# A change to a kernel

A Trainium2 kernel in Tile. Each change is traced through the code before it is run; then its result is given, and at the end why.

## The inputs

From the reference program:

~~~python
D_MODEL = 1024
BATCH = 1
SEQ = 256
DEPTH = 2
D_MIX = D_MODEL
D_RG = D_MIX // 2
RG_BLOCKS = 8
RG_BLOCK_W = D_RG // RG_BLOCKS
CONV_W = 4
RG_C = 8.0
GLA_HEADS = 4
GLA_VD = D_MIX - D_RG
GLA_KD = GLA_VD // 2
GLA_DK = GLA_KD // GLA_HEADS
GLA_DV = GLA_VD // GLA_HEADS
GLA_RANK = 16
GLA_TAU = 16.0
GLA_CHUNK = 64
D_IN = 2 * D_RG + 2 * GLA_KD + 2 * GLA_VD + GLA_RANK
D_FF = 2816
N_EXPERTS = 8
TOP_K = 2
N_DENSE = (DEPTH + 1) // 2
N_MOE = DEPTH // 2
EPS = 1e-6
DEPTH_2 = 1
GRID_W = 64
CTX_LEN = 256
HEAD_DIM = 64
A_HEADS = 4
R_HEADS = 4
R_DK = 64
R_DV = 128
A_QK = A_HEADS * 2 * HEAD_DIM
A_V = A_HEADS * 2 * HEAD_DIM
R_QK = R_HEADS * R_DK
R_V = R_HEADS * R_DV
D_IN_2 = 2 * A_QK + A_V + 2 * R_QK + 2 * R_V
D_MIX_2 = A_V + R_V
Q_BLOCK = 128
RET_CHUNK = 128
ROPE_BASE = 10000.0
N_EXPERTS_2 = 64
N_GROUPS = 8
TOPK_GROUPS = 4
TOP_K_2 = 8
D_EXPERT = D_MODEL // 4
D_SHARED = D_MODEL // 4
ROUTED_SCALE = 2.5
MOE_BLOCK = 128
NORM_EPS = 1e-6
_drawn_inputs = setup_inputs
def setup_inputs(seed=0):
    out = dict(first_inputs(seed))
    for name, value in second_inputs(seed + 1).items():
        if name != "x":
            out[name + "_2"] = value
    return out
def setup_inputs(seed=0):
    import zlib
    import numpy as np
    out = dict(_drawn_inputs(seed))
    spreads = {}
    factors = {'rg_ba': 31.975,
     'rg_bx': 6.36,
     'lambda_q2_2': 3.128,
     'lambda_k2_2': 8.0,
     'dattn_norm_g_2': 3.303,
     'ret_norm_g_2': 3.69}
    for name, (base, spread) in spreads.items():
        noise = np.random.default_rng([zlib.crc32(name.encode()), seed]).standard_normal(out[name].shape)
        drawn = base * np.exp(spread * noise) if base else spread * noise
        out[name] = __import__('jax').numpy.asarray(drawn.astype(out[name].dtype))
    for name, factor in factors.items():
        out[name] = (out[name] * factor).astype(out[name].dtype)
    return out
~~~

## The kernel

This version passes the check below. Parts that the changes do not touch are left out, as marked.

~~~python
import numpy as np
from contextlib import ExitStack
import concourse.bass as bass
import concourse.tile as tile
from concourse import mybir
F32 = mybir.dt.float32
F32R = mybir.dt.float32r
I32 = mybir.dt.int32
U32 = mybir.dt.uint32
AF = mybir.ActivationFunctionType
OP = mybir.AluOpType
AX = mybir.AxisListType
PSUM = bass.MemoryType.PSUM
EPS = 1e-6
BIG = 1.0e6
NBIG = 1.0e30
N1 = 8
N2 = 64
NU = 11
NSTAT = 2
NHEAVY = 8
RING = 7
NSPLIT = 4
MID = (5, 6)
PER2 = (0, 2, 1, 1, 1, 1, 1, 1, 1, 1, 1, 1)
EARLY2 = (3, 5)
FILL1 = (4, 4)
EARLY1 = (2, 4)
HALF2 = (5, 6)
AHEAD = 5
PER0 = (0, 0, 1, 1, 2, 1, 2, 2, 2, 1), (0, 0, 0, 0)
# ... lines 32 to 37 stand in the diff
def _cols():
    o = 0
    for name, n in (("c", 8), ("c2", 8), ("cc", 8), ("g1", 8), ("g2", 8), ("mix0", 8), ("ffn0", 8),
                    ("mix1", 8), ("ffn1", 8), ("cw0", 16), ("cw1", 16), ("cb0", 4), ("cb1", 4),
                    ("rb0", 8), ("rb1", 8), ("lam", 8), ("ret", 4), ("retb", 8), ("bg0", 2), ("bg1", 2),
                    ("gn0", 1), ("gn1", 1), ("dg", 1), ("rg", 1), ("rbias", 64)):
        PAR[name] = (o, o + n)
        o += n
    return o
NPAR = _cols()
CST = {}
def _ccols():
    o = 0
    for name, n in (("id", 128), ("tri", 128), ("ones", 128), ("iota", 128), ("causal", 64), ("lt8", 64),
                    ("sel", 384), ("pm", 4), ("cap", 64)):
        CST[name] = (o, o + n)
        o += n
    return o
NCST = _ccols()
def _consts():
    c = np.zeros((128, NCST), np.float32)
    def put(name, a):
        lo, hi = CST[name]
        c[:a.shape[0], lo:hi] = a
    p = np.arange(128, dtype=np.float32)
    put("id", np.eye(128))
    put("ones", np.ones((128, 128)))
    put("tri", (p[:, None] < p[None, :]).astype(np.float32))
    put("iota", np.broadcast_to(p[None], (128, 128)))
    put("causal", ((p[:, None] % 64) <= p[None, :64]).astype(np.float32))
    lt = (np.arange(8)[None, :] < np.arange(8)[:, None]).astype(np.float32)
    put("lt8", np.broadcast_to(lt.reshape(1, 64), (128, 64)))
    s = np.zeros((12, 12, 32), np.float32)
# ... lines 71 to 77 stand in the diff
    return c
def _consts2():
    p = np.arange(128, dtype=np.float32)
    rel = p[None, :] - p[:, None]
    one = np.ones((128, 1), np.float32)
    qi = np.concatenate([one[:64] * (p[None] + 1.0), one[64:] * (128.0 - p[None])])
    parts = [np.maximum(rel, 0.0), np.maximum(-rel, 0.0), (rel >= 0) * 0.125, (rel <= 0) * 0.125, qi]
    return np.concatenate(parts, 1).astype(np.float32)
def _rope():
    f32 = np.float32
    t = np.arange(256)
    rows = (t // 64).astype(f32)
    cols = (t % 64).astype(f32)
    inv = np.power(f32(10000.0), -np.arange(16, dtype=f32) / f32(16)).astype(f32)
    ang = np.stack([rows[:, None] * inv, cols[:, None] * inv], 1).astype(f32)
    c = np.cos(ang).astype(f32)
    s = np.sin(ang).astype(f32)
    cc = np.stack([c, c], 2).reshape(256, 64)
    ss = np.stack([-s, s], 2).reshape(256, 64)
    out = np.stack([np.tile(cc, (1, 4)), np.tile(ss, (1, 4))], 0)
    return np.ascontiguousarray(out.reshape(2, 2, 128, 256).transpose(2, 0, 1, 3).reshape(128, 1024))
def _tile_a(w, c0):
    return w[:, c0:c0 + 256].reshape(8, 128, 256).transpose(1, 0, 2).reshape(1, 128, 2048)
def _tile_b(w, c0):
    return w[:, c0:c0 + 512].reshape(2, 4, 128, 512).transpose(0, 2, 1, 3).reshape(2, 128, 2048)
def _units(w1, w3, w2):
    e, d, f = w1.shape
    u = f // 256
    out = np.empty((e, u, 3, 128, 2048), w1.dtype)
    o = out[:, :, :2].reshape(e, u, 2, 128, 4, 2, 256)
    o[..., 0, :] = w1.reshape(e, 2, 4, 128, u, 256).transpose(0, 4, 1, 3, 2, 5)
    o[..., 1, :] = w3.reshape(e, 2, 4, 128, u, 256).transpose(0, 4, 1, 3, 2, 5)
    out[:, :, :2] = o.reshape(e, u, 2, 128, 2048)
    out[:, :, 2] = w2.reshape(e, u, 2, 128, 1024).transpose(0, 1, 3, 2, 4).reshape(e, u, 128, 2048)
    return out.reshape(e * u * 3, 128, 2048)
def layout(I):
    I = {k: np.asarray(v) for k, v in I.items()}
    A = {}
    A["x"] = I["x"].reshape(256, 1024)
    A["xc"] = I["ctx_2"].reshape(256, 1024)
    def ada(w):
        out = []
        for k, n in ADA:
            c = w[:, 512 * k:512 * (k + n)].reshape(2 * n, 4 // n, 128, 512 * n)
            out.append(c.transpose(0, 2, 1, 3).reshape(2 * n, 128, 2048))
        return np.concatenate(out)
    A["wada"] = np.concatenate([ada(I["ada_w"][0]), ada(I["ada_w"][1]), ada(I["ada_w_2"][0])])
    A["bada"] = np.stack([I["ada_b"][0], I["ada_b"][1], I["ada_b_2"][0]]).reshape(3, 12, 512)
    dense = []
    for l in range(2):
        w = I["w_in"][l]
        dense += [_tile_a(w, 0), _tile_a(w, 256), _tile_a(w, 1024), _tile_a(w, 1280), _tile_b(w, 1536),
                  _tile_a(w, 512), _tile_a(w, 768), _tile_b(w, 2048)]
    for l in range(2):
        a, b = _tile_b(I["w_out"][l], 0), _tile_b(I["w_out"][l], 512)
        dense += [a[:1], b[:1], a[1:], b[1:]]
    w = I["w_in_2"][0]
    for c0 in (512, 768, 0, 256, 1024, 1280, 2048, 2304, 1792, 1536, 2560, 2816):
        dense.append(_tile_a(w, c0))
    a, b = _tile_b(I["w_out_2"][0], 0), _tile_b(I["w_out_2"][0], 512)
    dense += [a[:1], b[:1], a[1:], b[1:]]
    dense.append(_units(I["ffn_w1"], I["ffn_w3"], I["ffn_w2"]))
    dense.append(_units(I["shared_w1_2"], I["shared_w3_2"], I["shared_w2_2"]))
    A["wd"] = np.concatenate(dense)
    A["wm"] = _units(I["moe_w1"][0], I["moe_w3"][0], I["moe_w2"][0]).reshape(N1 * NU, 3, 128, 2048)
    A["we"] = _units(I["exp_w1_2"][0], I["exp_w3_2"][0], I["exp_w2_2"][0]).reshape(N2, 3, 128, 2048)
    A["wfl"] = np.stack([I["w_in"][l][:, 2560:2576].reshape(8, 128, 16).transpose(1, 0, 2).reshape(128, 128)
                         for l in range(2)])
    wab = np.zeros((2, 128, 2, 4, 128), I["rg_wa"].dtype)
    for l in range(2):
        for k, n in enumerate(("rg_wa", "rg_wx")):
            for b in range(8):
                r = (b % 2) * 64
                wab[l, r:r + 64, k, b // 2, r:r + 64] = I[n][l, b]
    A["wab"] = wab.reshape(2, 128, 1024)
    A["wg2"] = I["gla_wg2"]
    A["rw1"] = I["router_w"][0].reshape(8, 128, 8).transpose(1, 0, 2).reshape(128, 64)
    A["rw2"] = I["router_w_2"][0].reshape(8, 128, 64).transpose(1, 0, 2).reshape(128, 512)
    A["fg"] = np.stack([np.broadcast_to(I["final_g"], (128, 1024)),
                        np.broadcast_to(I["final_norm_g_2"], (128, 1024))])
    par = np.zeros((128, NPAR), np.float32)
    def put(name, a):
        lo, hi = PAR[name]
        par[:, lo:hi] = a
    def col(v, n):
        return v.reshape(n, 128).T
    put("c", col(I["c"], 8))
    put("c2", col(I["c_2"], 8))
    put("cc", col(I["c_ctx_2"], 8))
    put("g1", col(I["norm1_g_2"], 8))
    put("g2", col(I["norm2_g_2"], 8))
    for l in range(2):
        put("mix%d" % l, col(I["norm_mix_g"][l], 8))
        put("ffn%d" % l, col(I["norm_ffn_g"][l], 8))
        put("cw%d" % l, np.concatenate([col(I["rg_conv_w"][l, t], 4) for t in range(4)], 1))
        put("cb%d" % l, col(I["rg_conv_b"][l], 4))
        put("rb%d" % l, np.concatenate([col(I["rg_ba"][l], 4), col(I["rg_bx"][l], 4)], 1))
        put("bg%d" % l, col(I["gla_bg"][l], 2))
        put("gn%d" % l, I["gla_norm_g"][l].reshape(128, 1))
    put("lam", np.concatenate([col(I["rg_lambda"][0], 4), col(I["rg_lambda"][1], 4)], 1))
    rf, rb = I["ret_decay_fwd_2"].reshape(4), I["ret_decay_bwd_2"].reshape(4)
    put("ret", np.concatenate([np.broadcast_to(v[None], (64, 4)) for v in (rf, rb)]))
    put("dg", I["dattn_norm_g_2"].reshape(128, 1))
    put("rg", I["ret_norm_g_2"].reshape(128, 1))
    put("rbias", np.broadcast_to(I["router_bias_2"].reshape(1, 64), (128, 64)))
    put("retb", np.broadcast_to(np.concatenate([rf, rb])[None], (128, 8)))
# ... lines 184 to 196 left out
class Ring:
# ... lines 198 to 201 left out
    def add(self, srcs, split=True):
# ... lines 203 to 211 left out
    def ahead(self, n):
        while len(self.ready) + len(self.raw) + (self.half is not None) < n and self.at < len(self.order):
            self.load()
    def pull(self, eng=None):
        if self.half is not None:
            w, self.half = self.half, None
            self.gran.append(self.k.split(w[:, 1024:2048], eng))
# ... lines 219 to 222 left out
        if split:
            self.gran.append(self.k.split(w[:, 0:1024], eng))
# ... lines 225 to 227 left out
    def can_get(self):
        n = len(self.gran) + self.busy + (self.half is not None)
# ... lines 230 to 236 left out
    def early(self, n, raws, eng=None, hold=None):
        hold = self.hold if hold is None else hold
        while n > 0 and len(self.gran) + self.busy < NSPLIT and not hold:
            if self.half is None:
# ... lines 241 to 244 left out
            self.pull(eng)
            n -= len(self.gran) - k
    def get(self):
        while not self.raw:
            self.pull()
        return self.raw.pop(0)
    def granules(self, n, keep=False):
        while len(self.gran) < n or (len(self.gran) + self.busy < NSPLIT
                                     and (self.half is not None or self.ready or self.at < len(self.order))):
            if len(self.gran) >= n and (self.hold or self.half is None and len(self.raw) >= 3):
# ... lines 255 to 262 left out
class K:
    def __init__(self, ctx, tc, I, out, dbg=None, stop=None):
        self.ctx, self.tc, self.nc, self.I, self.out = ctx, tc, tc.nc, I, out
        self.dbg, self.stop = dbg or {}, stop
        nc = tc.nc
        self.V, self.S, self.G, self.T = nc.vector, nc.scalar, nc.gpsimd, nc.tensor
# ... lines 269 to 272 left out
    def pool(self, name, space=None):
        kw = dict(space=space) if space is not None else {}
# ... lines 275 to 284 left out
    def split(self, w, eng=None):
# ... lines 286 to 288 left out
        (eng or self.V).tensor_tensor(out=lo, in0=w, in1=hi.bitcast(F32), op=OP.subtract)
# ... lines 290 to 292 left out
    def mm3(self, out, x, w, start, stop):
        mm = self.T.matmul
        mm(out, x[0], w[0], start=start, stop=False, skip_group_check=True)
        mm(out, x[0], w[1], start=False, stop=False, skip_group_check=True)
        mm(out, x[1], w[0], start=False, stop=stop, skip_group_check=True)
    def fill(self, n=1, other=1):
        while self.fillers and (n > 0 and self.ring.can_get() if self.fillers[0][0] else other > 0):
            weights, f = self.fillers.pop(0)
            f()
            n -= weights
            other -= not weights
    def setup(self, pp):
        nc, sb, V, S = self.nc, self.sb, self.V, self.S
        I = self.I
        self.par = sb.tile([128, NPAR], F32, name="par")
        nc.scalar.dma_start(self.par, I["par"])
        lq = pp.tile([128, 4, 64], F32, name="lq")
        nc.scalar.dma_start(lq, I["lq"].rearrange("p (a b) -> p a b", a=4))
        self.x = sb.tile([128, 2, 1024], F32, name="x")
        nc.scalar.dma_start(self.x, I["x"].rearrange("(t p) d -> p t d", p=128))
        self.cst = sb.tile([128, NCST], F32, name="cst")
        nc.scalar.dma_start(self.cst, I["cst"])
        self.mhalf = sb.tile([128, 8], F32, name="mhalf")
        V.memset(self.mhalf, -0.5)
        self.cT = []
        for k, src in enumerate((("c",), ("c2", "cc"))):
            t = sb.tile([128, 8, 32], F32, name="cT%d" % k)
            a = sb.tile([128, 8 * len(src)], F32, name="cs%d" % k)
            for j, n in enumerate(src):
                S.activation(out=a[:, 8 * j:8 * j + 8], in_=self.p(n), func=AF.Silu)
                w = 32 // len(src)
                V.tensor_copy(t[:, :, j * w:(j + 1) * w],
                              a[:, 8 * j:8 * j + 8].unsqueeze(2).broadcast_to([128, 8, w]))
            self.cT.append(t)
        self.ident = self.c("id")
        self.ones = self.c("ones")
        n = 20
        lo = PAR["lam"][0]
        v = self.par[:, lo:lo + n]
        t = [pp.tile([128, n], F32, name="sp%d" % i) for i in range(7)]
        nv, al, e, s, s2, a, m = t
        V.tensor_scalar(out=nv, in0=v, scalar1=-1.0, scalar2=None, op0=OP.mult)
        V.tensor_tensor(out=al, in0=v, in1=nv, op=OP.max)
        S.activation(out=e, in_=al, func=AF.Exp, scale=-1.0)
        V.tensor_scalar(out=a, in0=e, scalar1=2.0, scalar2=None, op0=OP.add)
        V.reciprocal(out=s, in_=a)
        V.tensor_tensor(out=s, in0=s, in1=e, op=OP.mult)
        V.tensor_tensor(out=s2, in0=s, in1=s, op=OP.mult)
        V.tensor_scalar(out=a, in0=s2, scalar1=1.0 / 17, scalar2=1.0 / 15, op0=OP.mult, op1=OP.add)
        for k in (13, 11, 9, 7, 5, 3, 1):
            V.tensor_tensor(out=a, in0=a, in1=s2, op=OP.mult)
            V.tensor_scalar(out=a, in0=a, scalar1=1.0 / k, scalar2=None, op0=OP.add)
        V.tensor_tensor(out=a, in0=a, in1=s, op=OP.mult)
        V.tensor_scalar(out=m, in0=nv, scalar1=0.0, scalar2=None, op0=OP.max)
        self.sp = sb.tile([128, n], F32, name="sp")
        V.scalar_tensor_tensor(out=self.sp, in0=a, scalar=2.0, in1=m, op0=OP.mult, op1=OP.add)
        self.sp2 = sb.tile([128, 8], F32, name="sp2")
        V.tensor_scalar(out=self.sp2, in0=self.sp[:, :8], scalar1=2.0, scalar2=None, op0=OP.mult)
        self.nsp4 = sb.tile([128, 8], F32, name="nsp4")
        V.tensor_scalar(out=self.nsp4, in0=self.sp[:, :8], scalar1=-4.0, scalar2=None, op0=OP.mult)
        self.lg = sb.tile([128, 12], F32, name="lg")
        V.tensor_scalar(out=self.lg, in0=self.sp[:, 8:20], scalar1=-1.0, scalar2=None, op0=OP.mult)
        self.rbh = sb.tile([128, 16], F32, name="rbh")
        lo = PAR["rb0"][0]
        V.tensor_scalar(out=self.rbh, in0=self.par[:, lo:lo + 16], scalar1=0.5, scalar2=None, op0=OP.mult)
        self.gnh = sb.tile([128, 4], F32, name="gnh")
        lo = PAR["gn0"][0]
        V.tensor_scalar(out=self.gnh[:, 0:2], in0=self.par[:, lo:lo + 2], scalar1=0.5, scalar2=None, op0=OP.mult)
        V.tensor_scalar(out=self.gnh[:, 2:3], in0=self.p("dg"), scalar1=0.8, scalar2=None, op0=OP.mult)
        V.tensor_scalar(out=self.gnh[:, 3:4], in0=self.p("rg"), scalar1=0.5, scalar2=None, op0=OP.mult)
        pr = pp.tile([128, 2, 64], F32, name="lpr")
        V.tensor_tensor(out=pr, in0=lq[:, 0:2], in1=lq[:, 2:4], op=OP.mult)
        l2 = pp.tile([128, 2], F32, name="l2")
        V.reduce_sum(out=l2, in_=pr, axis=AX.X)
        S.activation(out=l2, in_=l2, func=AF.Exp)
        self.nlam = sb.tile([128, 1], F32, name="nlam")
        V.tensor_tensor(out=self.nlam, in0=l2[:, 1:2], in1=l2[:, 0:1], op=OP.subtract)
        lam_init = 0.8 - 0.6 * float(np.exp(-0.3 * 0))
        V.tensor_scalar(out=self.nlam, in0=self.nlam, scalar1=-lam_init, scalar2=None, op0=OP.add)
    def ada_piece(self, st, b, i, al):
        T, sb, l = self.T, self.sb, st["l"]
        k0, n = ADA[b]
        if b == 0 and i == 0:
# ... lines 376 to 388 stand in the diff
                         st["bada"], start=False, stop=True, skip_group_check=True)
            rows = st["rows", b] = sb.tile([128, 512], F32, name="adrow", tag="adrow", bufs=1)
            self.S.copy(rows, st["acc"])
    def ada_cols(self, st, b, al):
        T, V, sb, l = self.T, self.V, self.sb, st["l"]
        rows = st["rows", b]
        pt = al([128, 4, 128])
        for j in range(4):
            T.transpose(pt[:, j, :], rows[:, 128 * j:128 * j + 128], self.ident)
        v = pt.rearrange("p j (g r) -> p g j r", r=32)
        m = st["mod"][:, 8 * b:8 * b + 16]
        nm = ((("mix0", "mix1", "g1"), ("ffn0", "ffn1", "g2"))[b // 2])[l]
        V.tensor_copy(m.rearrange("p (g j) -> p g j", g=4), v[:, :, :, 0])
        mods = [("12"[b // 2], m)]
        if b == 0 and l == 2:
            mc = sb.tile([128, 16], F32, name="modc")
            V.tensor_copy(mc.rearrange("p (g j) -> p g j", g=4), v[:, :, :, 16])
            mods.append(("c", mc))
        for k, m in mods:
            A = st["A" + k] = sb.tile([128, 8], F32, name="A" + k, tag="A" + k, bufs=1 if k == "c" else 2)
            V.scalar_tensor_tensor(out=A, in0=m[:, 8:16], scalar=1.0, in1=self.p(nm), op0=OP.add, op1=OP.mult)
            st["B" + k] = m[:, 0:8]
    def ada_gate(self, st, b, al, j):
        nm = "gm" if b == 1 else "gf"
        if j == 0:
            st[nm] = self.sb.tile([128, 1024], F32, name=nm, tag=nm, bufs=1)
        pb = al([128, 512])
        for k in range(2):
            o = 32 * (j + 2 * k)
            self.T.matmul(pb, self.ident[:, o:o + 1].broadcast_to([128, 128]), st["rows", b], start=k == 0, stop=k == 1)
        self.S.copy(st[nm][:, 512 * j:512 * j + 512], pb)
    def ada_jobs(self, todo, pool, tag="a", bufs=1):
        def al(shape):
            return pool.tile(shape, F32, name="ada", tag=tag, bufs=bufs)
        def al2(shape):
            ps, tag, bufs = self.spare
            return ps.tile(shape, F32, name="ada", tag=tag, bufs=bufs)
        jobs, rest = [], []
        for st, b in todo:
            for i in range(2 * ADA[b][1]):
                jobs.append((True, lambda st=st, b=b, i=i: self.ada_piece(st, b, i, al)))
                if rest and i % 2 == 0:
                    jobs.append(rest.pop(0))
            while rest:
                jobs.append(rest.pop(0))
            if b % 2 == 0:
                rest = [(False, lambda st=st, b=b: self.ada_cols(st, b, al2))]
            else:
                rest = [(False, lambda st=st, b=b, j=j: self.ada_gate(st, b, al2, j)) for j in range(2)]
        return jobs + rest
    def rms(self, v, n):
        r = self.sb.tile([128, 8], F32, name="rstd", tag="rstd", bufs=2)
        self.G.tensor_tensor(out=r[:, :n], in0=v, in1=self.mhalf[:, :n], op=OP.pow)
        return r
    def msq(self):
        return self.sb.tile([128, 8], F32, name="msq", tag="msq", bufs=4)
    def norm(self, x, xn, ss=None, junk=None, raws=0):
        V, S = self.V, self.S
        v = self.msq()
        if ss is None:
            ss = self.msq()
            sq = [xn[:, 0], xn[:, 1]] if junk is None else junk
            S.activation(out=sq[0], in_=x[:, 0], func=AF.Square, scale=1.0 / 32, accum_out=ss[:, 0:1])
            V.scalar_tensor_tensor(out=sq[1], in0=x[:, 1], scalar=1.0 / 1024, in1=x[:, 1], op0=OP.mult, op1=OP.mult, accum_out=ss[:, 1:2])
            V.tensor_scalar(out=v[:, 0:2], in0=ss[:, 0:2], scalar1=EPS, scalar2=None, op0=OP.add)
        else:
            V.scalar_tensor_tensor(out=v[:, 0:2], in0=ss[:, 0:4:2], scalar=EPS, in1=ss[:, 1:4:2], op0=OP.add, op1=OP.add)
        r = self.rms(v[:, 0:2], 2)
        self.ring.early(1, raws, self.G)
        self.scaled(x, xn, r)
    def scaled(self, x, xn, r):
        V, S = self.V, self.S
        S.activation(out=xn[:, 0, 0:512], in_=x[:, 0, 0:512], func=AF.Copy, scale=r[:, 0:1])
        V.tensor_scalar(out=xn[:, 1], in0=x[:, 1], scalar1=r[:, 1:2], scalar2=None, op0=OP.mult)
        S.activation(out=xn[:, 0, 512:1024], in_=x[:, 0, 512:1024], func=AF.Copy, scale=r[:, 0:1])
    def act_tiles(self):
        hi = self.sb.tile([128, 8, 256], F32R, name="acth", tag="acth", bufs=2)
        lo = self.sb.tile([128, 8, 256], F32R, name="actl", tag="actl", bufs=2)
        return hi, lo
    def put(self, ps, A, B, hi, lo, on_act):
        V, S = self.V, self.S
        n = ps.shape[-1]
        t = self.sb.tile([128, 2, 256], F32, name="putt", tag="putt", bufs=3)[:, 0, :n]
        if on_act:
            S.activation(out=t, in_=ps, func=AF.Identity, bias=B, scale=A)
            S.copy(hi, t)
        else:
            S.activation(out=hi, in_=ps, func=AF.Identity, bias=B, scale=A)
            V.tensor_scalar(out=t, in0=ps, scalar1=A, scalar2=B, op0=OP.mult, op1=OP.add)
        return lambda: V.tensor_tensor(out=lo, in0=t, in1=hi.bitcast(F32), op=OP.subtract)
# ... lines 479 to 486 left out
    def to_T(self, xn, A, B, ps, tags, banks=None):
        hi, lo = self.act_tiles()
        V, S = self.V, self.S
        if banks is None:
# ... lines 491 to 501 left out
        def parts(dp):
            c = slice(2 * dp, 2 * dp + 2)
# ... lines 504 to 516 left out
    def proj_T(self, h, ps, w2s=None, after=()):
        for g in range(2):
            wh, wl = w2s[g] if w2s is not None else self.granule()
            for ct in range(2):
                for k in range(4):
# ... lines 522 to 525 left out
                    for i, (a, b) in enumerate(((wh, 0), (wh, 1), (wl, 0))):
                        mm(out, a[:, o:o + 128], h[b][:, d, :], start=(g == 0 and ct == 0 and k == 0 and i == 0),
                           stop=(g == 1 and k == 3 and i == 2), skip_group_check=True)
# ... lines 529 to 539 left out
    def proj_tok256(self, h, ps, w2s, after=()):
        for g in range(2):
            wh, wl = w2s[g]
            for k in range(4):
                d = 4 * g + k
                for t in range(2):
# ... lines 546 to 548 left out
                    for i, (a, b) in enumerate(((0, wh), (0, wl), (1, wh))):
                        mm(ps[:, t, :], x[a], b[:, o:o + 256], start=(d == 0 and t == 0 and i == 0),
                           stop=(d == 7 and i == 2), skip_group_check=True)
# ... lines 552 to 579 left out
    def add_gated(self, y, gate, t, cc, ss=None):
        V = self.V
        s = self.sb.tile([128, 512], F32, name="gty", tag="gty", bufs=1)
        V.tensor_tensor(out=s, in0=y, in1=gate[:, 512 * cc:512 * cc + 512], op=OP.mult)
        xs = self.x[:, t, 512 * cc:512 * cc + 512]
        V.tensor_tensor(out=xs, in0=xs, in1=s, op=OP.add)
        if ss is not None:
            self.S.activation(out=y, in_=xs, func=AF.Square, scale=1.0 / 32, accum_out=ss[:, 2 * t + cc:2 * t + cc + 1])
    def mixer(self, l, st, h, jobs):
        nc, V, S, T, sb, I = self.nc, self.V, self.S, self.T, self.sb, self.I
        flat = "p a b -> p (a b)"
        with self.pool("mx") as mp, self.pool("mxp", PSUM) as ps:
# ... lines 592 to 602 left out
            self.G.memset(qin, 0.0)
# ... lines 604 to 615 left out
            for d in range(8):
                for i, (a, k) in enumerate(((fh, 0), (fh, 1), (fl, 0))):
                    T.matmul(b[:16, :256], a[:, 16 * d:16 * d + 16], h[k][:, d, :], start=(d == 0 and i == 0),
                             stop=(d == 7 and i == 2), skip_group_check=True)
# ... lines 620 to 650 left out
            self.G.memset(rm, 1.0)
            self.G.memset(rm[:, :, 0:1], 0.0)
# ... lines 653 to 676 left out
            for r in range(2):
                pr = slice(64 * r, 64 * r + 64)
# ... lines 679 to 703 left out
            for n in range(4):
                r, t = (n % 2) * 64, n // 2
                for hd in range(4):
                    hb = (hd % 2) * 64
                    T.matmul(sps[hd % 2][r:r + 64, t, hd // 2, :], kl[hb:hb + 64, 4 * (hd // 2) + n, :],
                             q[hb:hb + 64, hd // 2, 64 * n:64 * n + 64], start=True, stop=True, skip_group_check=True)
# ... lines 710 to 721 left out
            self.G.memset(sT, 0.0)
# ... lines 723 to 746 left out
            for n in range(3):
                r, t = (n % 2) * 64, n // 2
                for hd in range(4):
                    hb = (hd % 2) * 64
                    T.matmul(ups[n % 2][hb:hb + 64, n // 2, hd // 2, :], ket[r:r + 64, t, 64 * hd:64 * hd + 64],
                             v[r:r + 64, t, 128 * hd:128 * hd + 128], start=True, stop=True, skip_group_check=True)
# ... lines 753 to 764 left out
            for j in range(2):
                c = slice(2 * j, 2 * j + 2)
# ... lines 767 to 778 left out
            for t in range(2):
                for hd in range(4):
                    T.matmul(po[t][:, 128 * hd:128 * hd + 128], sT[:, 2 * t + hd // 2, hd % 2, :], v[:, t, 128 * hd:128 * hd + 128],
                             start=True, stop=False, skip_group_check=True)
                    for n in (2 * t, 2 * t + 1):
                        if n:
                            r = (n % 2) * 64
                            T.matmul(po[t][r:r + 64, 128 * hd:128 * hd + 128], qin[:, hd // 2, hd % 2, 64 * n:64 * n + 64],
                                     stt[:, n - 1, hd // 2, :], start=False, stop=n % 2 == 1, skip_group_check=True)
# ... lines 788 to 806 left out
    def head_norm(self, sq, po, sg, mult=True):
        V = self.V
        ss = self.sb.tile([128, 8], F32, name="hss", tag="hss", bufs=1)
        V.reduce_sum(out=ss, in_=sq.rearrange("p t (a b) -> p (t a) b", a=4), axis=AX.X)
        v = self.msq()
        V.tensor_scalar(out=v, in0=ss, scalar1=1.0 / 128, scalar2=EPS, op0=OP.mult, op1=OP.add)
# ... lines 813 to 821 left out
        V, S, T = self.V, self.S, self.T
# ... lines 823 to 833 left out
    def ffn(self, h, nu, ps, finish, pool, nfill, tbufs, mid={}):
        V, S, T = self.V, self.S, self.T
        y = [[ps.tile([128, 512], F32, name="fy", tag="y", bufs=4) for _ in range(2)] for _ in range(2)]
        pend = None
        def second(u, G):
            b = ps.tile([128, 2, 2, 128], F32, name="gT", tag="t", bufs=tbufs)
            for f in range(2):
                for t in range(2):
                    T.transpose(b[:, f, t], G[t][:, 128 * f:128 * f + 128], self.ident)
# ... lines 843 to 858 left out
        for u in range(nu):
            hb = [ps.tile([128, 512], F32, name="fh", tag="h", bufs=2) for _ in range(2)]
            go = None
            for half in range(2):
                for g in range(2):
# ... lines 864 to 871 left out
                    if half == 0 and g == 1 and pend is not None:
                        go = second(*pend)
            G = []
            for t in range(2):
                s = pool.tile([128, 256], F32, name="si", tag="si", bufs=2)
                S.activation(out=s, in_=hb[t][:, 0:256], func=AF.Silu)
                gt = pool.tile([128, 256], F32, name="G", tag="G", bufs=2 * min(2, nu))
                V.tensor_tensor(out=gt, in0=s, in1=hb[t][:, 256:512], op=OP.mult)
                G.append(gt)
            if go is not None:
                go()
            pend = (u, G)
# ... lines 884 to 895 left out
    def gather_jobs(self, mp, ps, blocks, moe):
        V, S, T = self.V, self.S, self.T
        xnh, xnl, A, B, pos, gate = [moe[k] for k in ("xnh", "xnl", "A", "B", "pos", "gate")]
        nb = len(blocks)
        light = [len(blk) > 1 for blk in blocks]
        R = {}
# ... lines 902 to 912 left out
        def turned():
# ... lines 914 to 922 left out
            for j, blk in enumerate(blocks):
                o = 0
                for col, n in blk:
                    for t in range(2):
                        T.matmul(gp[o:o + n, j:j + 1], Pf[:, t, 128 * j + o:128 * j + o + n], gate[:, t, col:col + 1],
                                 start=t == 0, stop=t == 1, skip_group_check=True)
# ... lines 929 to 932 left out
        def place():
            def tile(shape, dt, tag):
                return self.sb.tile(shape, dt, name="xe", tag=tag, bufs=2)
            c = [slice(128 * j, 128 * j + 128) for j in range(nb)]
            if all(light):
                a = tile([128, 8, 256], F32, "acth")
                R["x"], R["at"] = [a[:, :, c[j]] for j in range(nb)], [(a, None, slice(0, 128 * nb), slice(0, 128 * nb))]
            elif not any(light):
                hi, lo = self.act_tiles()
                R["x"], R["at"] = [(hi[:, :, c[j]], lo[:, :, c[j]]) for j in range(nb)], [(hi, lo, slice(0, 128 * nb), slice(0, 128 * nb))]
            else:
                a, w = tile([128, 8, 128], F32, "actl"), tile([128, 2, 8, 128], F32R, "acth")
                R["x"] = [a if light[j] else (w[:, 0], w[:, 1]) for j in range(nb)]
                R["at"] = [(a, None, slice(0, 128), c[j]) if light[j] else (w[:, 0], w[:, 1], slice(0, 128), c[j]) for j in range(nb)]
        def part(d):
# ... lines 948 to 950 left out
            for t in range(2):
                for xx in (xnh, xnl):
                    T.matmul(b, xx[:, t, 128 * d:128 * d + 128], R["P"][:, t, :n], start=i == 0, stop=i == 3,
                             skip_group_check=True)
                    i += 1
            last = R.pop("last", None)
            for hi, lo, to, c in R["at"]:
                if lo is not None:
                    R["last"] = self.put(b[:, c], A[:, d:d + 1], B[:, d:d + 1], hi[:, d, to], lo[:, d, to], True)
# ... lines 960 to 963 left out
            if last is not None:
                last()
            if d == 7 and "last" in R:
                R.pop("last")()
        return [first] + [lambda d=d: part(d) for d in range(8)] + [turned], R
    def experts(self, groups, nu, moe, gp, mp, ps, R, extra, tail, lead=()):
        V, S, T = self.V, self.S, self.T
# ... lines 971 to 978 left out
        def second(st):
            G, u, y = st["G"], st["u"], st["y"]
            def flip():
                b = ps.tile([128, 2, 128], F32, name="gT", tag="t", bufs=2)
                for f in range(2):
                    T.transpose(b[:, f], G[:, 128 * f:128 * f + 128], self.ident)
# ... lines 985 to 993 left out
            def go():
                if st["light"]:
                    w2 = [self.ring.get(), self.ring.get()]
                    g = st["g"]
                    for f in range(2):
                        for cc in range(2):
                            for e in range(2):
                                mm(y[cc][64 * e:64 * e + 64, :], g[:, f, 64 * e:64 * e + 64],
                                   w2[e][:, 1024 * f + 512 * cc:1024 * f + 512 * cc + 512], start=f == 0, stop=f == 1,
                                   skip_group_check=True)
# ... lines 1004 to 1012 left out
        def scatter(st, last=False):
# ... lines 1014 to 1017 left out
            for cc in range(2):
                c = slice(512 * cc, 512 * cc + 512)
# ... lines 1020 to 1022 left out
            for cc in range(2):
                c = slice(512 * cc, 512 * cc + 512)
                V.tensor_tensor(out=yl[:, c], in0=yg[cc], in1=yh[:, c].bitcast(F32), op=OP.subtract)
            def job(cc, t):
                c = slice(512 * cc, 512 * cc + 512)
                b = ps.tile([128, 512], F32, name="sc", tag="ty"[t] if last else "t", bufs=(2, 4)[t] if last else 2)
                mm(b, PT[:, j, t], yh[:, c], start=True, stop=False, skip_group_check=True)
                mm(b, PT[:, j, t], yl[:, c], start=False, stop=True, skip_group_check=True)
                V.tensor_tensor(out=self.x[:, t, c], in0=self.x[:, t, c], in1=b, op=OP.add)
                return tail(t, cc, b) if last else None
            return [lambda cc=cc, t=t: job(cc, t) for cc in range(2) for t in range(2)]
        for gi, blocks in enumerate(groups):
# ... lines 1035 to 1043 left out
            for j, blk in enumerate(blocks):
# ... lines 1045 to 1047 left out
                for u in range(nu):
                    hb = ps.tile([128, 512], F32, name="eh", tag="h", bufs=2)
                    go = None
                    if pend is not None:
                        flip, go = second(pend)
                        urgent.insert(0, flip)
                    for half in range(2):
                        if light:
                            w = [self.ring.get(), self.ring.get()]
                        for k in range(4):
                            d = 4 * half + k
                            if light:
                                for e in range(2):
                                    mm(hb[64 * e:64 * e + 64, :], x[:, d, 64 * e:64 * e + 64],
                                       w[e][:, 512 * k:512 * k + 512], start=d == 0, stop=d == 7, skip_group_check=True)
# ... lines 1063 to 1068 left out
                            if nu == 1 and go is not None and light and not pend["light"] and d in HALF2:
# ... lines 1070 to 1074 left out
                    if nu == 1 and go is not None and not pend["light"]:
# ... lines 1076 to 1078 left out
                    G = mp.tile([128, 256], F32, name="G", tag="G", bufs=2)
                    V.scalar_tensor_tensor(out=G, in0=hb[:, 256:512], scalar=R["gs"][:, j:j + 1], in1=si, op0=OP.mult, op1=OP.mult)
                    if go is not None:
# ... lines 1082 to 1086 left out
                    pend = dict(G=G, u=u, y=y, light=light, R=R, j=j)
            R = nxt
# ... lines 1089 to 1098 left out
        for f in scatter(pend, True):
            self.ring.early(1, 0, self.G)
            nxt = f()
            if then is not None:
# ... lines 1103 to 1105 left out
    def dense_fallback(self, n, src, gtab, moe, ps):
        tc, nc, V, S, T = self.tc, self.nc, self.V, self.S, self.T
        xnh, xnl, A, B, gf = [moe[k] for k in ("xnh", "xnl", "A", "B", "gf")]
        mm = T.matmul
        with self.pool("fb") as fp:
            h = self.sb.tile([128, 8, 256], F32, name="hfb", tag="actl", bufs=2)
            for dp in range(4):
                b = ps.tile([128, 2, 256], F32, name="fbt", tag="t", bufs=2)
                for k in range(2):
                    d = 2 * dp + k
                    for t in range(2):
                        o = b[:, k, 128 * t:128 * t + 128]
                        mm(o, xnh[:, t, 128 * d:128 * d + 128].bitcast(F32), self.ident, start=True, stop=False, skip_group_check=True)
                        mm(o, xnl[:, t, 128 * d:128 * d + 128].bitcast(F32), self.ident, start=False, stop=True, skip_group_check=True)
# ... lines 1120 to 1124 left out
            G = fp.tile([128, 2, 256], F32, name="Gfb")
            gT = fp.tile([128, 2, 128], F32, name="gTfb")
            with tc.For_i(0, n) as i:
# ... lines 1128 to 1139 left out
                for t in range(2):
                    S.activation(out=si, in_=hb[t][:, 0:256], func=AF.Silu)
                    V.scalar_tensor_tensor(out=G[:, t], in0=hb[t][:, 256:512], scalar=ga[:, t], in1=si, op0=OP.mult, op1=OP.mult)
                load(2)
                for t in range(2):
                    b = ps.tile([128, 2, 128], F32, name="fbg", tag="t", bufs=2)
                    for f in range(2):
                        T.transpose(b[:, f], G[:, t, 128 * f:128 * f + 128], self.ident)
# ... lines 1148 to 1153 left out
    def xn_parts(self, xn, xnh, xnl, t, eng=None):
        self.S.copy(xnh[:, t], xn[:, t])
        (eng or self.V).tensor_tensor(out=xnl[:, t], in0=xn[:, t], in1=xnh[:, t].bitcast(F32), op=OP.subtract)
# ... lines 1157 to 1160 left out
        S, V, w = self.S, self.V, self.rw
# ... lines 1162 to 1164 left out
        V.tensor_tensor(out=wl, in0=w, in1=wh.bitcast(F32), op=OP.subtract)
        return wh, wl
    def router(self, rp, ps, wh, wl, n, h):
        S, V, T = self.S, self.V, self.T
        b = ps.tile([128, 512], F32, name="lgT", tag="t", bufs=2)
        for d in range(8):
            for i, (a, k) in enumerate(((wh, 0), (wh, 1), (wl, 0))):
                T.matmul(b[:n, :256], a[:, n * d:n * d + n], h[k][:, d, :], start=(d == 0 and i == 0), stop=(d == 7 and i == 2),
                         skip_group_check=True)
# ... lines 1174 to 1180 left out
        V = self.V
# ... lines 1182 to 1185 left out
        V.tensor_tensor(out=gt, in0=o, in1=e, op=OP.is_gt)
        V.tensor_tensor(out=eq, in0=o, in1=e, op=OP.is_equal)
# ... lines 1188 to 1190 left out
        V.tensor_tensor(out=gt, in0=gt, in1=eq, op=OP.add)
        r = rp.tile([128, 2, 8], F32, name="rank8", tag="rank8", bufs=1)
        V.reduce_sum(out=r, in_=gt, axis=AX.X)
        return r
    def moe1(self, st, st2, ss, hcf):
        nc, tc, V, S, T, I = self.nc, self.tc, self.V, self.S, self.T, self.I
        A, B = st["A2"], st["B2"]
        with self.pool("me") as mp, self.pool("mep", PSUM) as ps, self.pool("eg") as gp:
# ... lines 1199 to 1207 left out
            with self.pool("rt") as rp:
# ... lines 1209 to 1218 left out
                for t in range(2):
                    self.xn_parts(xn, xnh, xnl, t, self.G)
                for t in range(2):
                    S.activation(out=gate[:, t], in_=lg[:, t], func=AF.Exp, bias=nm[:, t:t + 1])
                self.ring.early(2, 8, self.G, False)
# ... lines 1224 to 1228 left out
                tri, ones = self.c("tri"), self.ones
                T.matmul(b[:, 0], tri, sel[:, 0], start=True, stop=True, skip_group_check=True)
                T.matmul(b[:, 1], ones, sel[:, 0], start=True, stop=False, skip_group_check=True)
                T.matmul(b[:, 1], tri, sel[:, 1], start=False, stop=True, skip_group_check=True)
# ... lines 1233 to 1241 left out
                on = rp.tile([128, 1], F32, name="on")
# ... lines 1243 to 1248 left out
                for i, f in enumerate(jobs):
                    f()
                    if i == 2:
                        fb = ps.tile([128, 512], F32, name="flp", tag="t", bufs=2)
                        T.matmul(fb[0:1, 0:1], on, ones[:, 0:1], start=True, stop=True)
                        V.tensor_copy(flag, fb[0:1, 0:1])
                    if i in EARLY1:
# ... lines 1256 to 1274 left out
            with self.pool("ex") as ep:
# ... lines 1276 to 1278 left out
                def parts(k):
                    if k == 0:
                        out["hc"] = self.act_tiles()
                    c = slice(4 * k, 4 * k + 4)
# ... lines 1283 to 1294 left out
    def mixer2(self, st, jobs, hc, sx, su):
        nc, V, S, T, sb, I = self.nc, self.V, self.S, self.T, self.sb, self.I
        mm = T.matmul
        with self.pool("m2") as mp, self.pool("m2p", PSUM) as ps:
# ... lines 1299 to 1306 left out
            def proj(hh, w2s, f1=None, f2=None):
                b = bank([128, 2, 256], "h")
                def then(f):
                    if hh is h:
                        self.ring.busy -= 1
                    if f is not None:
# ... lines 1313 to 1335 left out
            def roped(b, twice=None):
# ... lines 1337 to 1344 left out
                if twice is not None:
# ... lines 1346 to 1378 left out
            pm = self.c("pm")
            S.activation(out=kd[:, 0:4], in_=lg[:, 4:8], func=AF.Exp, scale=pm[:, 1:2])
            S.activation(out=kd[:, 4:8], in_=lg[:, 8:12], func=AF.Exp, scale=pm[:, 0:1])
# ... lines 1382 to 1415 left out
            def att_c(u):
                hd, t = units[u]
                for k in range(4):
                    mm(oa[t][:, 128 * hd:128 * hd + 128], st8[u][:, k], dv[:, k // 2, k % 2, 128 * hd:128 * hd + 128],
                       start=k == 0, stop=k == 3, skip_group_check=True)
# ... lines 1421 to 1444 left out
            def kvm(k, i0, tiles):
                b = bank([128, 4, 128], "t")
                for i, t in enumerate(tiles):
                    for hd in range(4):
                        mm(b[64 * i:64 * i + 64, hd], k[:, i, 64 * hd:64 * hd + 64], rv[:, i0, t, 128 * hd:128 * hd + 128],
                           start=True, stop=True, skip_group_check=True)
# ... lines 1451 to 1512 left out
            def scores(t):
                s = bank([128, 4, 128], "t")
                for hd in range(4):
                    mm(s[:, hd], rkT[:, hd, 128 * t:128 * t + 128], rqT[0:64, hd, 128 * t:128 * t + 128],
                       start=True, stop=True, skip_group_check=True)
# ... lines 1518 to 1526 left out
            def out(t):
                for hd in range(4):
                    o = po[t][:, 128 * hd:128 * hd + 128]
                    mm(o, sT[t][:, hd], rv[:, 1, t, 128 * hd:128 * hd + 128], start=True, stop=False, skip_group_check=True)
                    mm(o, qdec[:, hd, t, :], Sx[t][:, hd, :], start=False, stop=True, skip_group_check=True)
# ... lines 1532 to 1545 left out
    def moe2(self, st, ss):
        nc, tc, V, S, T, I, sb = self.nc, self.tc, self.V, self.S, self.T, self.I, self.sb
        A, B = st["A2"], st["B2"]
        with self.pool("me") as mp, self.pool("mep", PSUM) as ps, self.pool("eg") as gp:
# ... lines 1550 to 1557 left out
            with self.pool("sh") as sp, self.pool("rt") as rp:
# ... lines 1559 to 1567 left out
                self.ring.early(1, 0, self.G, False)
# ... lines 1569 to 1571 left out
                self.ring.early(1, 0, self.G, False)
# ... lines 1573 to 1605 left out
                for t in range(2):
                    V.tensor_tensor_scan(out=cum[:, t], data0=self.ones[:, :64], data1=eq[:, t], initial=0.0, op0=OP.mult, op1=OP.add)
# ... lines 1608 to 1616 left out
                pm = self.c("pm")[:64]
# ... lines 1618 to 1623 left out
                def slots():
                    b = ps.tile([128, 512], F32, name="cntp", tag="t", bufs=2)
                    for t in range(2):
                        T.matmul(b[:64, 0:1], mk[:, t], self.ones[:, 0:1], start=t == 0, stop=t == 1, skip_group_check=True)
                    V.tensor_copy(cnt, b[:64, 0:1])
                    V.scalar_tensor_tensor(out=key, in0=cnt, scalar=64.0, in1=pm[:, 3:4], op0=OP.mult, op1=OP.add)
                    V.scalar_tensor_tensor(out=key, in0=pm[:, 2:3], scalar=BIG, in1=key, op0=OP.mult, op1=OP.add)
                    V.tensor_scalar(out=dg, in0=ident[:64, :64], scalar1=key, scalar2=None, op0=OP.mult)
                    b = ps.tile([128, 512], F32, name="posT", tag="t", bufs=2)
                    T.matmul(b[:64, 0:256], mk[:, 0], tri2, start=True, stop=False, skip_group_check=True)
                    T.matmul(b[:64, 128:256], mk[:, 1], tri2[:, 0:128], start=False, stop=True, skip_group_check=True)
                    S.copy(posT, b[:64, 0:256])
                def ranks():
                    b = ps.tile([128, 512], F32, name="keyr", tag="t", bufs=2)
                    T.matmul(b[:64, 0:64], self.ones[:64, :64], dg, start=True, stop=True)
# ... lines 1639 to 1651 left out
                T.matmul(b[0:1, 0:64], pm[:, 0:1], perm, start=True, stop=True, skip_group_check=True)
                T.matmul(b[0:1, 64:128], cnt, perm, start=True, stop=True, skip_group_check=True)
# ... lines 1654 to 1660 left out
                for i, a in enumerate((posT, gT)):
                    for t in range(2):
                        T.matmul(b[:, i, t], a[:, 128 * t:128 * t + 128], perm, start=True, stop=True, skip_group_check=True)
# ... lines 1664 to 1683 left out
            with tc.If(fl > 0):
                with self.pool("fg") as fp:
# ... lines 1686 to 1696 left out
                    for t in range(2):
                        T.matmul(b[:, t], pT[:, 128 + 128 * t:256 + 128 * t], pT[:, 0:64], start=True, stop=True, skip_group_check=True)
                    V.tensor_copy(gtab, b)
                    self.dense_fallback(N2, I["we"], gtab, moe, ps)
            with self.pool("ex") as ep:
# ... lines 1702 to 1712 left out
                for cc in range(2):
                    c = slice(512 * cc, 512 * cc + 512)
# ... lines 1715 to 1718 left out
    def groups2(self):
        nh = NSTAT + NHEAVY
        heavy = [((k, 128),) for k in range(nh)]
        light = [((k, 64), (k + 1, 64)) for k in range(nh, N2, 2)]
        seq, heavy = heavy[:NSTAT], heavy[NSTAT:]
# ... lines 1724 to 1728 left out
    def units(self, src, n, between=None):
        for u in range(n + 1):
# ... lines 1731 to 1734 left out
            if between is not None and u < n:
                between(u)
    def moe2_tiles(self, fixed):
        I, nc = self.I, self.nc
        regs = {}
        def tile_of(k, i):
            def f():
                if k < NSTAT:
# ... lines 1743 to 1754 left out
        n = max(i for i, (k, _) in enumerate(seq) if k < NSTAT)
        cut = next(i for i, (k, _) in enumerate(seq) if k >= NSTAT)
        assert sorted(k for k, _ in seq[:cut])[-1] < NSTAT
        for k, i in (seq[:cut] if fixed else seq[cut:]):
            self.ring.add([tile_of(k, i)], split=k < NSTAT + NHEAVY)
    def run(self):
        I = self.I
# ... lines 1762 to 1834 left out
        ring.add(ada(2, 3), split=False)
# ... lines 1836 to 1853 left out
    arrays, I = {}, {}
# ... lines 1855 to 1857 left out
        I[name] = nc.dram_tensor(f"in_{name}_dram", a.shape, mybir.dt.from_np(a.dtype), kind="ExternalInput").ap()
# ... lines 1859 to 1864 left out
~~~

## The check

Each version is built for the chip and then run in the instruction-level simulator with its race detector on. The run must end, and the outputs must be finite and agree with the reference within bounds. A version can fail by a data race, a semaphore race, a deadlock, NaN or inf, wrong values, a read of memory that it has not written, or a refusal by the build. The simulator fills memory that was never written with NaN and refuses most reads of bytes that still belong to an earlier tile. Tile gives a tile its slot at its first write; tiles of one tag take their slots in the order in which the code first writes them, while other ready work may be reordered; a deadlock over slots is found when the kernel is built.

## Change 1, to the kernel above

~~~diff
--- before.py
+++ after.py
@@ -32,6 +32,7 @@
 PER1 = (0, 1, 1, 1, 1, 1, 1, 1, 1, 1), (1, 1, 1, 0)
 EARLY = (2, 2, 2)
 FILLF = 1
+ADAENG = {(1, 0): "G"}
 GAP = (4, 4)
 ADA = ((0, 4), (4, 2), (6, 4), (10, 2))
 PAR = {}
@@ -71,7 +72,7 @@
     for k in range(12):
         s[k, k] = 1.0
     put("sel", s.reshape(12, 384))
-    put("pm", np.stack([p, 127.0 - p, np.where(p < NSTAT, 1.0, 0.0), 63.0 - p], 1))
+    put("pm", np.stack([p, 127.0 - p, np.where(p < NSTAT, NSTAT - p, 0.0), 63.0 - p], 1))
     cap = np.full((64,), 64.0, np.float32)
     cap[:NSTAT + NHEAVY] = 128.0
     put("cap", np.broadcast_to(cap[None], (128, 64)))
@@ -376,13 +377,30 @@
             st["bada"] = sb.tile([12, 512], F32, name="bada", tag="bada", bufs=1)
             self.nc.scalar.dma_start(st["bada"], self.I["bada"][l])
             st["mod"] = sb.tile([128, 32], F32, name="mod%d" % l, tag="mod", bufs=2)
-        if i == 0:
-            st["acc"] = al([128, 512])
+        eng, last = {"V": self.V, "G": self.G}.get(ADAENG.get((l, b))), i == 2 * n - 1
         w = self.ring.get()
-        for j in range(4):
-            T.matmul(st["acc"][32 * j:32 * j + 32, :], self.cT[l // 2][:, 4 // n * i + j // n, :], w[:, 512 * j:512 * j + 512],
-                     start=i == 0, stop=i == 2 * n - 1 and j >= n, skip_group_check=True)
-        if i == 2 * n - 1:
+        if eng is None:
+            if i == 0:
+                st["acc"] = al([128, 512])
+            for j in range(4):
+                T.matmul(st["acc"][32 * j:32 * j + 32, :], self.cT[l // 2][:, 4 // n * i + j // n, :], w[:, 512 * j:512 * j + 512],
+                         start=i == 0, stop=last and j >= n, skip_group_check=True)
+        else:
+            if i == 0:
+                st["sum"] = w
+            for j in range(4):
+                c = slice(512 * j, 512 * j + 512)
+                a, v, cv = st["sum"][:, c], w[:, c], self.cT[l // 2][:, 4 // n * i + j // n, 0:1]
+                if i == 0:
+                    eng.tensor_scalar(out=a, in0=v, scalar1=cv, scalar2=None, op0=OP.mult)
+                else:
+                    eng.scalar_tensor_tensor(out=a, in0=v, scalar=cv, in1=a, op0=OP.mult, op1=OP.add)
+            if last:
+                st["acc"] = al([128, 512])
+                for j in range(4):
+                    T.matmul(st["acc"][32 * j:32 * j + 32, :], self.ones[:, 0:32], st["sum"][:, 512 * j:512 * j + 512],
+                             start=True, stop=j >= n, skip_group_check=True)
+        if last:
             for g in range(n):
                 o = CST["sel"][0] + 32 * (k0 + g)
                 T.matmul(st["acc"][32 * g:32 * g + 32, :], self.cst[0:12, o:o + 32],
~~~

### Trace

1. Hunks in order.
   - New constant `ADAENG = {(1, 0): "G"}`, keyed by (l, b).
   - Column 2 of the constant block `pm` goes from 1.0 to `NSTAT - p` on the rows p < NSTAT. With NSTAT = 2, that is 2 on row 0 and 1 on row 1. The shape stays [128, 4].
   - `ada_piece`: the `acc` allocation, formerly before `self.ring.get()` at i == 0, moves into a branch. For (1, 0), the piece tiles are scaled and summed on GpSimd into the first piece's own ring tile, kept as `st["sum"]`. Four matmuls with `ones` then fill the four 32-partition groups of `acc` at the last piece. The bias matmuls and the copy to `rows` remain, under `if last:`.

2. `pm`. Does any printed reader break when column 2 reaches 2? `mixer2` uses `pm[:, 1:2]` and `pm[:, 0:1]`. The rank row uses `pm[:, 0:1]`. Only `slots` reads column 2: `V.scalar_tensor_tensor(out=key, in0=pm[:, 2:3], scalar=BIG, in1=key, ...)`, where key was 64*cnt + 63 - p.
   The count is at most 256, so the old part is at most 16447. The new key is at most 2,016,447, an integer well below 2^24, which fp32 holds exactly. Expert 0 lies above 2,000,000 and expert 1 between 1,000,000 and about 1,016,446. All others stay at or below 16445. The keys stay distinct.
   What changes is the order inside the static pair: formerly by count, now always 0 then 1. The static slots `k < NSTAT` are loaded by `tile_of` lines that are left out. If they take expert k for slot k, the new order agrees with them on every input, and the old one only when expert 0 has the larger count or ties. The permutation drives positions and gates as well, so ordering and data move together. The array is copied into a float32 block by `put`. No printed line contradicts the new order.

3. Which pieces take the new branch? `ADAENG.get((l, b))` is "G" only for l = 1, b = 0. There `k0, n = ADA[0]` gives k0 = 0, n = 4, so i runs 0 to 7 (`2 * ADA[b][1]` jobs). Every other pair gets `{...}.get(None)`, hence None, and the old matmuls. For those, `last and j >= n` equals the old stop expression. The order of `al` and `ring.get()` is swapped, but neither writes anything to the other's tile.

4. Arithmetic of the new branch. The layout `ada` for n = 4 reshapes to (8, 1, 128, 2048): piece i holds rows 128i to 128i+127 and columns 0 to 2047.
   - Old: group j accumulates cT[:, i + j//4] = cT[:, i] against w[:, 512j:512j+512].
   - New: `4 // n * i + j // n` is again i, since j // 4 = 0 for j = 0..3.
   - Trip i = 0: sum = w0 * cT[:, 0, 0:1].
   - Trip i = 3: sum = w3 * cT[:, 3, 0] + sum.
   - Trip i = 7: the last addition.
   The matmul by ones then sums over the 128 partitions and puts that same row on 32 output rows.
   Is column 0 of cT representative of all 32? `cT[l // 2]` is cT[0], built from `("c",)`, so w = 32 // 1 and one broadcast fills all 32 columns. The two forms are equal up to fp32 rounding. The layer that needs two different columns is l = 2, which is not in the table.

5. In-place use. At i = 0, `a` and `v` are the same slice, and each element is read before its own result is written with the same pattern. VectorE's two-port overlap hazard concerns shifted partial overlap on VectorE; this is identical addressing on GpSimd. For i ≥ 1, `in1=a, out=a` is again identical. Every byte of `sum` is loaded by the ring DMA first, so no NaN arises.
   Does another reader want the original first piece? `self.raw.pop(0)` hands the tile out once, so none is shown.

6. Ordering on GpSimd. The Trainium skill (GPSIMD reference) warns that consecutive Pool instructions are no barrier between cores when one reads partitions another core wrote. Here each instruction covers all 128 partitions with dim 0 unchanged, so core k rereads its own 16 partitions. Tile also tracks the write-to-read dependency on `sum` and the Pool-to-TensorE dependency before the ones matmul. No hand-written semaphore is added.

7. Operand legality on GpSimd. `sum`, `w` and `cT` are all SBUF; no PSUM operand reaches G. `cv` is [128, 1] fp32. `w` is used as an fp32 matmul operand beside `cT` in the old branch, so the elementwise types match, and the ones matmul pairs fp32 with fp32. Is `scalar_tensor_tensor` accepted on this engine? The kernel's printed uses of G are `tensor_tensor`, including `pow`, and `memset`. The Trainium skill does not say which engines carry the scalar-tensor-tensor form. Nothing printed refuses it; this stays a residual risk for the build.

8. PSUM. `acc` is [128, 512] fp32, 2048 bytes, one bank. Group j writes partitions 32j to 32j+31 with start=True, and the skill's zero region is bank × quadrant, so the four starts do not clear one another. The bias matmuls follow with start=False on quadrants g = 0..3 and add where the bits are set.
   Stop is False for all four ones matmuls, as j >= 4 never holds, and the bias matmul closes with stop=True. All 128 rows are written before `self.S.copy(rows, st["acc"])`. The `a`-tag slot is now held only for the last job, and the pool is the one that job had to use before.

9. Ring slots. The first piece's slot is now held from piece 0 until the ones matmuls after piece 7, where each piece formerly freed its slot after four matmuls. RING = 7 while eight pieces are needed, so: does the load of piece 7 wait for piece 0's slot?
   If slots were bound by strict rotation, it would, and the cycle would be piece 7 load → release of sum → matmul → piece 7. The language text says slots come from a free pool, with a release per tile once its accessors are done. Pieces 1 to 6 are each released after their four Pool instructions, and none of those depends on a later load, so piece 7 can take one of theirs.
   The ring then runs with six circulating slots, if RING is its `bufs`; the pool line is left out.

10. Does six starve other consumers meanwhile? Layer-1 modulation is needed for layer 1's mixing norm, so its jobs belong before that; the exact mix lies in lines left out. Granule users free a raw tile once both halves are split. The piece jobs take one raw each through `get`. The gate in `fill`, `self.ring.can_get()`, counts granules rather than the held sum, and its body is only partly printed. The expert paths that hold pairs of raw tiles come in later layers. No printed line requires seven unconsumed tiles at once, so no cycle is established.

11. Pool order. The piece instructions wait for their own loads; `rms` and `early(..., self.G)` share the queue. Loads are taken in ring order, so a Pool instruction that waits for load k sits behind only work whose inputs come earlier or from elsewhere. This can cost time, but no circular wait shows.

12. Weighing. Arithmetic, quadrants, in-place reuse and the key magnitudes close on printed lines. The riskiest new access is the long-lived `st["sum"]` in the ring, closed by the free-pool allocation together with the release of pieces 1 to 6. The unresolved remainder is a slot deadlock if allocation rotates or other raws fill the ring, then a build refusal of the GpSimd instruction. The forecast is a pass.

Verdict before the run: it passes the check (chance of passing: 75 in 100).

### Result

The version was refused by the build.

~~~text
ValueError: I-1611: Engine Pool is invalid for TensorScalarPtr instruction. Must be DVE. A scalar_tensor_tensor runs only on the Vector engine (DVE), and the compiler refuses the program. Use nc.vector.scalar_tensor_tensor
  line 902, in ffn: self.fill(nfill)
  line 302, in fill: f()
  line 447, in <lambda>: jobs.append((True, lambda st=st, b=b, i=i: self.ada_piece(st, b, i, al)))
  line 397, in ada_piece: eng.scalar_tensor_tensor(out=a, in0=v, scalar=cv, in1=a, op0=OP.mult, op1=OP.add)
~~~

## Trying a fix

Step 7 left open whether GpSimd accepts `scalar_tensor_tensor`; I-1611 refuses it at line 397, reached for (1, 0) at i >= 1, and names DVE. The multiplication and addition must become separate GpSimd instructions, so that `ADAENG` keeps its engine; scaling inside `w` needs no further tile.

~~~diff
--- before.py
+++ after.py
@@ -395,5 +395,6 @@
                     eng.tensor_scalar(out=a, in0=v, scalar1=cv, scalar2=None, op0=OP.mult)
                 else:
-                    eng.scalar_tensor_tensor(out=a, in0=v, scalar=cv, in1=a, op0=OP.mult, op1=OP.add)
+                    eng.tensor_scalar(out=v, in0=v, scalar1=cv, scalar2=None, op0=OP.mult)
+                    eng.tensor_tensor(out=a, in0=a, in1=v, op=OP.add)
             if last:
                 st["acc"] = al([128, 512])
~~~

The piece at i = 0 already issued the same `tensor_scalar` form before line 397 stopped the build, and `tensor_tensor` is used on GpSimd elsewhere. Each column slice of `w` is scaled once, then added, on unchanged partitions, and no tile is added. What remains is a later legality check on the pointer scalar, or a slot deadlock because `st["sum"]` holds one ring tile through eight pieces. Both look less likely than a pass. Chance of passing: 80 in 100.

The patched version passed the check.

The run confirms that the check accepts `tensor_scalar` followed by `tensor_tensor` on GpSimd, and that the long-lived `st["sum"]` causes no slot deadlock under this check; the patched version was not run on a chip. The patch cures the fault, and the summing stays on GpSimd. It gives up the fused multiply-add: each slice from i = 1 on takes two instructions. No other printed line needs mending.

## Why change 1 failed

The build's message gives the deciding rule: a `scalar_tensor_tensor` is for the Vector engine alone. Nothing about shapes, values or timing enters it. Before the change, block (1, 0) was computed by matmuls on TensorE, and the printed `scalar_tensor_tensor` calls were issued on `V`, so no printed line broke the rule.

On a chip. The build refuses this version, so no program exists and nothing reaches a chip.

The trace in hindsight. Step 7 asked the deciding question, "Is `scalar_tensor_tensor` accepted on this engine?", and left it open: "Nothing printed refuses it". Step 12 then ranked it below a slot deadlock and forecast a pass, although a legality fault would be certain on every schedule.

The printed code did give a warning: every `scalar_tensor_tensor` printed before the change is issued on `V`, while printed direct calls on `self.G` are `memset` and `tensor_tensor`; `split` and `xn_parts`, when handed `self.G` as `eng`, also issue `tensor_tensor`. The edit used a new instruction type on Pool, and the absence of a rule was taken for permission.

The deadlock doubt of steps 9 and 10 did not show: the patched version still holds `st["sum"]` across pieces 0 to 7, and it passed. Step 2's key order also stays in the patched version.

To carry over. When a change moves arithmetic to another engine, check each instruction type against the engines it may run on; a `scalar_tensor_tensor` on GpSimd is refused, while a `tensor_scalar` multiplication followed by a `tensor_tensor` addition, both fp32 in SBUF as here, builds there.
